# A change to a kernel

A Trainium2 kernel in raw Bass. Each change is traced through the code before it is run; then its result is given, and at the end why.

## The inputs

From the reference program:

~~~python
D_MODEL = 2048
BATCH = 1
SEQ = 256
DEPTH = 2
CHUNK = 64
D_MIX = D_MODEL
N_MIXERS = 4
GROUP_W = D_MIX // N_MIXERS
LRU_HEADS = 4
LRU_BLOCK = GROUP_W // LRU_HEADS
LRU_CONV = 4
LRU_C = 8.0
SCONV_W = 3
GLA_HEADS = 4
GLA_DK = GROUP_W // (2 * GLA_HEADS)
GLA_DV = GROUP_W // GLA_HEADS
GLA_RANK = 16
GLA_TAU = 16.0
ATT_HEADS = 4
ATT_HD = GROUP_W // ATT_HEADS
ATT_PREV_CHUNKS = 8
ATT_BAND = ATT_PREV_CHUNKS + 1
REL_CLIP = 256
N_GROUPS = 4
EXPERTS_PER_GROUP = 4
N_EXPERTS = N_GROUPS * EXPERTS_PER_GROUP
TOP_K = 2
D_EXPERT = D_MODEL // 4
LN_EPS = 1e-5
RMS_EPS = 1e-6
DN_ALPHA = (2 * DEPTH) ** 0.25
DN_BETA = (8 * DEPTH) ** -0.25
IN_SPLITS = (GROUP_W, GROUP_W,
             GROUP_W, GROUP_W, GROUP_W,
             GLA_HEADS * GLA_DK, GLA_HEADS * GLA_DK, GROUP_W, GROUP_W, GLA_RANK,
             GROUP_W, GROUP_W, GROUP_W)
D_IN = sum(IN_SPLITS)
SPLIT_POINTS = tuple(int(p) for p in np.cumsum(IN_SPLITS)[:-1])
~~~

The reference program's inputs, by name, type and shape:

~~~text
x: float32 [1, 256, 2048]
ln0_g: float32 [2048]
ln0_b: float32 [2048]
w_in: float32 [2, 2048, 5648]
conv_a_w: float32 [2, 4, 512]
conv_a_b: float32 [2, 512]
lru_wa: float32 [2, 4, 128, 128]
lru_ba: float32 [2, 512]
lru_wx: float32 [2, 4, 128, 128]
lru_bx: float32 [2, 512]
lru_lam: float32 [2, 512]
conv_b_w: float32 [2, 3, 512]
gla_wa2: float32 [2, 16, 256]
gla_ba2: float32 [2, 256]
gla_norm_w: float32 [2, 512]
att_rel_bias: float32 [2, 4, 513]
w_out: float32 [2, 2048, 2048]
ln1_g: float32 [2, 2048]
ln1_b: float32 [2, 2048]
w_rg: float32 [2, 2048, 4]
b_rg: float32 [2, 4]
w_re: float32 [2, 2048, 16]
b_re: float32 [2, 16]
w_gate: float32 [2, 16, 2048, 512]
w_up: float32 [2, 16, 2048, 512]
w_down: float32 [2, 16, 512, 2048]
ln2_g: float32 [2, 2048]
ln2_b: float32 [2, 2048]
~~~

## The kernel

This version passes the check below. Parts that the changes do not touch are left out, as marked.

~~~python
from contextlib import ExitStack
import itertools
import numpy as np
import concourse.bass as bass
from concourse import mybir
F32 = mybir.dt.float32
F32R = mybir.dt.float32r
I32 = mybir.dt.int32
U32 = mybir.dt.uint32
ALU = mybir.AluOpType
ACT = mybir.ActivationFunctionType
AX = mybir.AxisListType
P = 128
BLK = 32
# ... lines 15 to 23 left out
ROWS = {"conv_a_w": (0, 16), "conv_a_b": (16, 4), "lru_ba": (20, 4), "lru_bx": (24, 4), "lru_lam": (28, 4),
        "conv_b_w": (32, 12), "gla_ba2": (44, 2), "gla_norm_w": (46, 4)}
NROWS = 50
class Signal:
    def __init__(self, sem, per_layer):
        self.sem, self.per_layer = sem, per_layer
    def at(self, layer, k):
        return layer * self.per_layer + k
def trunk(nc, x, ln0_g, ln0_b, w_in, conv_a_w, conv_a_b, lru_wa, lru_ba, lru_wx, lru_bx, lru_lam, conv_b_w,
          gla_wa2, gla_ba2, gla_norm_w, att_rel_bias, w_out, ln1_g, ln1_b, w_rg, b_rg, w_re, b_re,
          w_gate, w_up, w_down, ln2_g, ln2_b, out):
    _, T, D = x.shape
    L, E = w_gate.shape[0], w_gate.shape[1]
    F = w_gate.shape[3]
    KD = D // P
    KF = F // P
    NT = T // P
    CH = 64
    HEADS = 4
    G = w_rg.shape[2]
    NR = G + E
    NB_MAX = 2 * T // BLK + E
    N_IN = len(W_IN)
    N_OUT = D // 512
# ... lines 48 to 50 left out
    SLOTS = 9
    PER_E = 6
    FIXED = 2
    assert NQ % UNITS == 0 and T == 256 and D == 2048 and F == 512
# ... lines 55 to 58 left out
    with ctx:
        def sb(name, shape, dt=F32):
            return ctx.enter_context(nc.sbuf_tensor(name, shape, dt))
        def semaphore(name):
            return ctx.enter_context(nc.semaphore(name))
        def signal(name, per_layer):
            return Signal(semaphore(name), per_layer)
        h = sb("h", [P, NT, D])
        room_at = (nc.sbuf_base + 31) // 32 * 32
        room = sb("room", [P, 184 * KB])
# ... lines 69 to 72 left out
        def area(kib, words):
            return room[:, (96 + kib) * KB:(96 + kib) * KB + words]
        def unit(kib):
            return area(kib, 1024)
# ... lines 77 to 82 left out
        w_hi = [part(f"w_hi_{i}", [P, 4, 512], at) for i, at in enumerate(
# ... lines 84 to 88 left out
        gb_in = late(16, 2 * D).rearrange("p (m n) -> p m n", m=2)
        c_qk, a_qT, b_c = unit(48), unit(48), unit(48)
        c_aT, c_wa2 = area(52, T), area(53, 256)
        c_wca = area(54, KD * 32).rearrange("p (k r) -> p k r", k=KD)
        c_sq, b_p = unit(52), unit(52)
        a_PT = blocks(area(52, HEADS * 384), HEADS)
        c_bcum, c_t1 = area(56, 512), area(58, 512)
        c_rs, b_cv = unit(56), unit(56)
        c_qd, c_ki, c_ke = area(60, 512), area(62, 512), area(64, 512)
        r_g, a_H = unit(60), area(62, 1024)
        r_x, a_kT, b_h = unit(66), unit(66), unit(66)
        r_w = area(70, 1024).rearrange("p (m h j) -> p m h j", m=2, h=HEADS)
        r_d = unit(70)
        c_keT = area(74, 512).rearrange("p (t c) -> p t c", t=NT)
        c_scT = blocks(unit(76), 8)
        a_P = blocks(area(74, HEADS * 384), HEADS)
        c_v, c_g = unit(80), unit(80)
        c_state = area(84, 3 * 256).rearrange("p (n b v) -> p n b v", n=3, b=2)
        a_v = unit(84)
# ... lines 108 to 114 stand in the diff
        wb_sum = area(68, 32)
        lgp = area(82, T)
# ... lines 117 to 123 stand in the diff
        slot_weight = area(51, 4 * BLK + 1)[:, 4 * BLK:4 * BLK + 1]
        wide = area(74, D)
        hmid, sgate, hmT = area(82, P), area(82, 2 * P)[:, P:2 * P], area(87, 2 * P)[:, P:2 * P]
        hot = area(87, NT * BLK).rearrange("p (t s) -> p t s", t=NT)
        block_iota = area(87, 3 * BLK)[:, 2 * BLK:3 * BLK]
        place_iota = area(87, 4 * BLK)[:, 3 * BLK:4 * BLK]
        par_rows = area(60, P)
        ident, ones, before, anti = sb("ident", [P, P]), sb("ones", [P, P]), sb("before", [P, P]), sb("anti", [P, P])
        causal = sb("causal", [P, P])
        par = sb("par", [P, L, NROWS])
        cs, csn = sb("cs", [P, L, 4]), sb("csn", [P, L, 4])
        sp = sb("sp", [P, 4, L * 4])
        lnc = sb("lnc", [P, 1 + 2 * L, 2, KD])
        fold = sb("fold", [P, 32])
        below = sb("below", [P, 4, 4])
        iota = sb("iota", [P, BLK])
        limits = sb("limits", [P, T // BLK - 1])
        slot_of = sb("slot_of", [P, 1])
        stats = sb("stats", [P, NT, 4, 6])
        mv = sb("mv", [P, NT, 2])
        rstd = sb("rstd", [P, NT, 2])
        sums, mean_neg, eps_col = sb("sums", [P, NT, 5]), sb("mean_neg", [P, NT]), sb("eps_col", [P, 1])
        nmax, rsum = sb("nmax", [P, 2, HEADS]), sb("rsum", [P, 2, HEADS])
        blast = sb("blast", [P, 8])
        br = sb("br", [P, NR])
        def small(at, shape):
            n = int(np.prod(shape))
            ap = area(83, 512)[:, at:at + n]
            if len(shape) == 2:
                return ap.rearrange("p (a b) -> p a b", b=shape[1])
            return ap.rearrange("p (a b c) -> p a b c", b=shape[1], c=shape[2])
# ... lines 155 to 162 left out
        ex, top_1 = small(256, (NT, 5)), small(272, (NT, 5, 1))
        gval, wts = small(266, (NT, 1)), small(268, (2, NT, 1))
        M = small(294, (3, NT, 16))
        pos, pos12 = small(390, (NT, 16)), small(422, (2, NT, 1))
# ... lines 167 to 177 stand in the diff
        ps = ctx.enter_context(nc.psum_tensor("ps", [P, 8, 512], F32))
        def banks(b, n):
            return ps[:, b:b + n, :].rearrange("p b n -> p (b n)")
        def w_raw(i):
            return room[:, i * 2048:i * 2048 + 2048].rearrange("p (k n) -> p k n", k=4)
        def slot_words(u):
            at = SLOT_KIB[u % SLOTS] * KB
# ... lines 185 to 189 left out
        w_loaded = [semaphore(f"w_loaded_{i}") for i in range(UNITS)]
        w_rounded, w_split, w_used = (signal(n, NQ) for n in ("w_rounded", "w_split", "w_used"))
        unit_loaded = [semaphore(f"unit_loaded_{s}") for s in range(SLOTS)]
        x_loaded = [[semaphore(f"x_loaded_{t}{i}") for i in range(2)] for t in range(NT)]
        par_loaded, lnc_loaded, lnc0_loaded = semaphore("par_loaded"), semaphore("lnc_loaded"), semaphore("lnc0_loaded")
        mask_ready = signal("mask_ready", 1)
        small_loaded, bias_loaded = signal("small_loaded", 16 * 5), signal("bias_loaded", 16)
        pads_ready = semaphore("pads_ready")
        router_loaded = signal("router_loaded", 16 * 4)
        lru_loaded = signal("lru_loaded", 16 * 2)
        gb_in_loaded = semaphore("gb_in_loaded")
        gb1_loaded = signal("gb1_loaded", 32)
        stored = semaphore("stored")
        consts = semaphore("consts")
        par_T, par_ready = semaphore("par_T"), semaphore("par_ready")
        sp_in, sp_exp, cs_ready = semaphore("sp_in"), semaphore("sp_exp"), semaphore("cs_ready")
        eps_ready = semaphore("eps_ready")
        sc_last, last_added, std_last = (
            signal("sc_last", 4 * NT), signal("last_added", 4 * NT), signal("std_last", NT))
        var_ready, std_ready = semaphore("var_ready"), semaphore("std_ready")
        xn_ready = [semaphore(f"xn_ready_{t}") for t in range(NT)]
        xnT_done, hT_act, hT_dve = (semaphore(n) for n in ("xnT_done", "hT_act", "hT_dve"))
        h_ready = semaphore("h_ready")
        hT_rounded, hT_split = signal("hT_rounded", 5), signal("hT_split", 5)
        z_evac = signal("z_evac", 2 * (N_IN - 1))
        out_first, res_add = signal("out_first", 1), signal("res_add", 2 * N_OUT)
        att_scores, att_max, att_exp, att_prob = (signal(n, 1) for n in ("att_scores", "att_max", "att_exp", "att_prob"))
        att_pT, att_pTs, att_o, att_done = (signal(n, 1) for n in ("att_pT", "att_pTs", "att_o", "att_done"))
        ca_done, ca_evac, la_done, la_abs, la_ln, bc_ready = (
            signal(n, 1) for n in ("ca_done", "ca_evac", "la_done", "la_abs", "la_ln", "bc_ready"))
        exps_ready, qk_ready, sc_zero = (signal(n, 1) for n in ("exps_ready", "qk_ready", "sc_zero"))
        ke_T, ke_evac, gsc_done, gsc_evac = (signal(n, 1) for n in ("ke_T", "ke_evac", "gsc_done", "gsc_evac"))
        kv_done, state_ready, go_done, sq_ready, ms_done, ms_sqrt, rs_done, gla_done = (
            signal(n, 1) for n in ("kv_done", "state_ready", "go_done", "sq_ready", "ms_done", "ms_sqrt", "rs_done",
                                   "gla_done"))
        u_ready, gates_done, gates_free, at_ready, om_ready, mult_ready, lru_done = (
            signal(n, 1) for n in ("u_ready", "gates_done", "gates_free", "at_ready", "om_ready", "mult_ready",
                                   "lru_done"))
        mixb_ready = signal("mixb_ready", 2)
        mix_rounded, mix_split = signal("mix_rounded", 4), signal("mix_split", 4)
        lgp_done, lgp_ready = signal("lgp_done", NT), signal("lgp_ready", NT)
        half_turned, hr_act, hr_dve = signal("half_turned", 4 * NT), signal("hr_act", 6), signal("hr_dve", 2)
        wr_ready, wb_done = signal("wr_ready", 1), signal("wb_done", 1)
# ... lines 233 to 239 stand in the diff
            signal(n, 1) for n in ("first_hot", "first_gathered", "first_rows", "first_turned"))
        hot_ready, xrow_done, xrow_ready, xT_done, xe_ready, gu_done, sg_ready, hm_ready, hmT_done, hmT_ready = (
            semaphore(n) for n in ("hot_ready", "xrow_done", "xrow_ready", "xT_done", "xe_ready", "gu_done",
                                   "sg_ready", "hm_ready", "hmT_done", "hmT_ready"))
        y_done, y_ready, place_ready, sc_done, added = (
            semaphore(n) for n in ("y_done", "y_ready", "place_ready", "sc_done", "added"))
        gu_quarter, y_half = [semaphore(f"gu_quarter_{i}") for i in range(3)], semaphore("y_half")
        block = ctx.enter_context(nc.Block())
        def expert_row(eng, row, e):
            lo, hi = {0: (1, T // BLK), 1: (0, 4096), 2: (0, E - 1), 3: (1, 4096), 4: (E, NB_MAX), 5: (E - 1, 4096)}[row]
# ... lines 250 to 252 left out
        def load_parameters(eng, l):
            for name, ap in (("conv_a_w", conv_a_w), ("conv_b_w", conv_b_w)):
                r0, n = ROWS[name]
                eng.dma_start(par_rows[l * NROWS + r0:l * NROWS + r0 + n, :],
                              ap[l].rearrange("k (b c) -> (k b) c", c=P)).then_inc(par_loaded, 16)
            for name, ap in (("conv_a_b", conv_a_b), ("lru_ba", lru_ba), ("lru_bx", lru_bx), ("lru_lam", lru_lam),
                             ("gla_ba2", gla_ba2), ("gla_norm_w", gla_norm_w)):
                r0, n = ROWS[name]
                eng.dma_start(par_rows[l * NROWS + r0:l * NROWS + r0 + n, :],
                              ap[l].rearrange("(b c) -> b c", c=P)).then_inc(par_loaded, 16)
        @block.sync
        def _(eng):
# ... lines 265 to 275 left out
            def load_entry(l):
                if l:
                    last_block = expert_row(eng, 3, E - 1)
# ... lines 279 to 285 left out
                if l == 0:
                    for v in range(2 * L):
                        for m in range(2):
                            src = ((ln1_g, ln1_b), (ln2_g, ln2_b))[v % 2][m][v // 2]
# ... lines 290 to 298 left out
            def load_vectors(g, b):
                for m, v in enumerate((g, b)):
                    eng.dma_start(gb_in[:, m, :], v.rearrange("(o n) -> o n", o=1).to_broadcast([P, D])
# ... lines 302 to 307 left out
            for l in range(L):
                for m, w in enumerate((lru_wa, lru_wx)):
                    eng.dma_start(r_w[:, m, :, :], w[l].rearrange("h i j -> i h j")).then_inc(lru_loaded.sem, 16)
                for n in range(UNITS, 18):
                    load_quarter(l, n)
                eng.wait_ge(gsc_done.sem, gsc_done.at(l, 1))
                rb = att_rel_bias[l]
# ... lines 315 to 320 stand in the diff
                eng.dma_start(wr[:, :, 0:G], w_rg[l].rearrange("(p k) g -> p k g", k=KD)).then_inc(router_loaded.sem, 16)
                eng.dma_start(wr[:, :, G:NR], w_re[l].rearrange("(p k) g -> p k g", k=KD)).then_inc(router_loaded.sem, 16)
                eng.dma_start(br[:, 0:G], b_rg[l:l + 1].to_broadcast([P, G])).then_inc(router_loaded.sem, 16)
                eng.dma_start(br[:, G:NR], b_re[l:l + 1].to_broadcast([P, E])).then_inc(router_loaded.sem, 16)
# ... lines 325 to 327 left out
                def weights(w, e):
                    if e < FIXED:
                        return w[l, e]
# ... lines 331 to 340 stand in the diff
                        number = expert_row(eng, 2, e)
                    if u >= SLOTS:
                        if u == SLOTS:
                            eng.wait_ge(tab_first.sem, tab_first.at(l, 1))
                        if u == SLOTS or (u - SLOTS) % PER_E == 0:
                            last_block = expert_row(eng, 3, (u - SLOTS) // PER_E)
                        eng.wait_ge((*gu_quarter, gu_done, y_half, y_done)[(u - SLOTS) % PER_E], last_block)
# ... lines 348 to 355 left out
                    if i < 4:
                        for m, w in enumerate((w_gate, w_up)):
                            src = weights(w, e).rearrange("(p k) n -> p k n", k=KD)
                            eng.dma_start(unit_gu(u)[:, m], src[:, 4 * i:4 * i + 4, :]).then_inc(unit_loaded[u % SLOTS], 16)
                    else:
                        src = weights(w_down, e).rearrange("(k p) n -> p k n", p=P)
                        for f in range(2):
                            eng.dma_start(unit_down(u)[:, f, :], src[:, 2 * (i - 4) + f, :]
                                          ).then_inc(unit_loaded[u % SLOTS], 16)
                if l + 1 < L:
                    load_entry(l + 1)
                else:
                    eng.wait_ge(y_done, expert_row(eng, 3, E - 1))
# ... lines 369 to 371 left out
            for i in range(2):
                sl = slice(i * D // 2, (i + 1) * D // 2)
# ... lines 374 to 379 left out
        def _(eng):
            for t in (ident, before, anti):
                eng.memset(t[:], 0.0)
# ... lines 383 to 388 stand in the diff
            eng.affine_select(out=anti[:], in_=anti[:], compare_op=ALU.not_equal, fill=1.0, base=-(P - 1),
                              pattern=[[1, P]], channel_multiplier=1)
            eng.affine_select(out=before[:], in_=before[:], compare_op=ALU.is_ge, fill=1.0, base=0,
# ... lines 392 to 395 left out
                     allow_small_or_imprecise_dtypes=True)
            eng.iota(limits[:], pattern=[[BLK, T // BLK - 1]], base=BLK, channel_multiplier=0,
# ... lines 398 to 404 stand in the diff
            for e in range(FIXED):
                eng.memset(first_key[:, e:e + 1], 1000.0 * (FIXED - e))
# ... lines 407 to 427 left out
        def _(eng):
# ... lines 429 to 466 left out
            for m, v in enumerate((ln0_g, ln0_b)):
# ... lines 468 to 475 left out
            for l in range(L):
# ... lines 477 to 514 left out
                for m, (dst, name) in enumerate(((r_r, "lru_ba"), (r_i, "lru_bx"))):
                    for b in range(4):
                        col = ROWS[name][0] + b
                        last = eng.activation(dst[:, b * T:b * T + T], banks(4 + 2 * m, 2)[:, b * T:b * T + T],
# ... lines 519 to 541 left out
                eng.activation(c_sq, banks(4, 2), ACT.Square).then_inc(sq_ready.sem, 1)
                eng.wait_ge(ms_done.sem, ms_done.at(l, 1))
                eng.activation(c_rs, banks(6, 2), ACT.Identity, bias=RMS_EPS, scale=1.0 / P)
# ... lines 545 to 566 left out
                eng.activation(mixT[:, 12:16, :].rearrange("p k t -> p (k t)"), banks(4, 2), ACT.Copy
# ... lines 568 to 591 left out
                def by_features(t):
                    eng.activation(h_k[:, t], h[:, t, :].rearrange("a (p k) -> a k p", k=KD), ACT.Copy
                                   ).then_inc(hk_ready.sem, 1)
# ... lines 595 to 612 left out
                with eng.Fori(0, nb) as j:
# ... lines 614 to 623 left out
                    eng.activation(y_hi[:], ps[:, 2, :], ACT.Identity, scale=slot_weight).then_inc(y_ready, 1)
# ... lines 625 to 640 left out
        def _(eng):
# ... lines 642 to 655 left out
            def keep_busy(n, bank):
                for _ in range(n):
                    eng.matmul(ps[:, bank, 0:P], ones[:], ident[:], start=True, stop=True)
# ... lines 659 to 665 left out
            for l in range(L):
                def project(s, first, end, between=None):
# ... lines 668 to 670 left out
                    for q in range(first, end):
# ... lines 672 to 674 left out
                        for ks, o in itertools.product(parts, range(2 if name in TOKEN_MAJOR else 4)):
                            if s == 0 and o == 0:
                                eng.wait_ge(hT_split.sem, hT_split.at(l, q + 2 if q else ks[0] // 2 + 1))
                            for k in ks:
                                kk = 4 * q + k
                                hi, lo = w_hi[n % 4][:, k, :], w_lo[n % UNITS][:, k, :]
                                for j, (x_, w_) in enumerate(((hT_hi, hi), (hT_hi, lo), (hT_lo, hi))):
# ... lines 682 to 693 left out
                if l == 0:
                    eng.wait_ge(par_loaded, 16 * 8 * L)
                    eng.transpose(ps[:, 6, 0:L * NROWS], par_rows[0:L * NROWS, :], ident[0:L * NROWS, 0:L * NROWS]
                                  ).then_inc(par_T, 1)
                eng.wait_ge(small_loaded.sem, small_loaded.at(l, 80))
                for k in range(KD):
                    c = 32 * (k % 4)
                    last = eng.matmul(ps[c:c + 32, 4, 0:T], c_wca[:, k, :], hT[:, k, :], start=(k < 4), stop=(k >= KD - 4),
                                      tile_position=(0, c))
# ... lines 703 to 711 left out
                for b in range(2):
                    for t in range(NT):
                        last = eng.transpose(ps[:, 6, t * 256 + b * P:t * 256 + b * P + P],
                                             c_ke[:, b * T + t * P:b * T + t * P + P], ident[:])
                last.then_inc(ke_T.sem, 1)
                for par_ in range(2):
                    for b in range(2):
                        r0 = par_ * 64
                        for t in range(NT):
                            c0 = b * T + t * P
                            last = eng.matmul(ps[:, 4 + par_, (b * NT + t) * P:(b * NT + t) * P + P],
                                              c_ki[r0:r0 + 64, c0:c0 + P], c_qd[r0:r0 + 64, c0:c0 + P],
# ... lines 724 to 731 left out
                for m in range(2):
                    for b in range(4):
                        last = eng.matmul(banks(4 + 2 * m, 2)[:, b * T:b * T + T], r_w[:, m, b, :],
# ... lines 735 to 740 left out
                for n in range(3):
                    r0 = (n % 2) * CH
                    for b in range(2):
                        last = eng.matmul(ps[:, 4 + n, b * 256:b * 256 + 256],
                                          c_keT[r0:r0 + CH, n // 2, b * P:b * P + P],
                                          vv[r0:r0 + CH, n // 2, b * 256:b * 256 + 256], start=True, stop=True)
# ... lines 747 to 749 left out
                def gla_head(hd):
                    b, r0 = hd // 2, (hd % 2) * 64
                    for t in range(NT):
# ... lines 753 to 755 left out
                        for n in (2 * t, 2 * t + 1):
                            if n:
                                o0 = b * T + n * CH
                                last = eng.matmul(ps[:, 4 + hd % 2, o0:o0 + CH], c_state[r0:r0 + 64, n - 1, b, :],
                                                  c_qd[r0:r0 + 64, b * T + n * CH:b * T + n * CH + CH],
# ... lines 761 to 787 left out
                for hd in range(HEADS):
                    for c in range(3):
                        last = eng.transpose(ps[:, 4 + hd, c * P:c * P + P], a_P[:, hd, c * P:c * P + P], ident[:])
# ... lines 791 to 803 left out
                def turn_half(t):
                    eng.wait_ge(xn_ready[t], 2 * l + 2)
                    for b in range(4):
                        for k in range(4):
                            last = eng.transpose(ps[:, 4 - 4 * t + b, k * P:k * P + P], h[:, t, 4 * b + k:D:KD], ident[:])
                        last.then_inc(half_turned.sem, 1)
                def router(t):
# ... lines 811 to 813 left out
                    for k in range(KD):
                        c = 32 * (k % 4)
                        last = eng.matmul(ps[c:c + 32, 4, t * P:t * P + P], wr[:, k, :], hT_r[:, k, t * P:t * P + P],
                                          start=(k < 4), stop=(k >= KD - 4), tile_position=(0, c))
# ... lines 818 to 821 left out
                for c in range(N_OUT):
# ... lines 823 to 828 left out
                    def half(q, t):
# ... lines 830 to 832 left out
                        for k in range(4):
                            hi, lo = w_hi[n % 4][:, k, :], w_lo[n % UNITS][:, k, :]
                            for j, (m, w) in enumerate(((mix_hi[k0], hi), (mix_hi[k0], lo), (mix_lo[k0], hi))):
# ... lines 836 to 855 left out
                        eng.wait_ge(wr_ready.sem, wr_ready.at(l, 1))
                        eng.matmul(ps[:, 7, 0:NR], ones[:], wb_sum[:, 0:NR], start=True, stop=True).then_inc(wb_done.sem, 1)
                eng.wait_ge(fold_ready, 1)
# ... lines 859 to 871 stand in the diff
                        for c in range(4):
                            r0 = BLK * c
                            last = eng.matmul(ps[r0:r0 + BLK, 3, :], hot[:, t, :],
                                              h_k[:, t, 4 * c:4 * c + 4, :],
                                              start=(t == 0), stop=(t == NT - 1), tile_position=(0, r0))
                    last.then_inc(done, 1)
                def turn_rows(ready, count, done):
                    eng.wait_ge(ready, count)
                    for q in range(4):
                        last = eng.transpose(ps[:, 3, q * P:q * P + P], xrow[:, q * P:q * P + P], ident[:])
                    last.then_inc(done, 1)
                def scatter_rows(bank, c, t):
                    r0 = BLK * c
                    for i, y in enumerate((y_hi, y_lo)):
                        last = eng.matmul(ps[:, bank, :], place[r0:r0 + BLK, t * P:t * P + P], y[r0:r0 + BLK, :],
                                          start=(i == 0), stop=(i == 1), tile_position=(r0, 0))
                    return last
                def scatter(g, t):
# ... lines 890 to 892 left out
                    for c in range(4):
                        r0 = BLK * c
                        eng.wait_ge(added, g * 8 + 4 * t + c + 13)
                        scatter_rows(4 + c, c, t).then_inc(sc_done, 1)
                def place_block(g):
                    eng.wait_ge(weighed_ready, g + 1)
                    for t in range(NT):
                        for c in range(4):
                            r0 = BLK * c
                            last = eng.matmul(ps[r0:r0 + BLK, 1, P + t * P:P + t * P + P], marked[:, t, :], ident[:],
                                              start=True, stop=True, tile_position=(0, r0))
                    for t in range(NT):
                        for c in range(4):
                            r0 = BLK * c
# ... lines 907 to 916 stand in the diff
                        loaded(u)
                        for k in range(4):
                            x0 = (4 * k + i) * BLK
                            for c in range(4):
                                r0 = BLK * c
                                last = eng.matmul(ps[r0:r0 + BLK, 0, 0:2 * P], xe[:, x0:x0 + BLK],
                                                  unit_gu(u)[:, :, k, c * P:c * P + P],
                                                  start=(i == 0 and k == 0), stop=(i == 3 and k == 3), tile_position=(0, r0))
                        if i < 3:
                            last.then_inc(gu_quarter[i], 1)
                    last.then_inc(gu_done, 1)
                    gather(hot_ready, g + 1, xrow_done)
                    scatter(g, 0)
                    eng.wait_ge(hm_ready, g + 1)
                    eng.transpose(ps[:, 1, 0:P], hmid, ident[:]).then_inc(hmT_done, 1)
                    turn_rows(xrow_ready, g + 1, xT_done)
                    eng.wait_ge(hmT_ready, g + 1)
                    for f in range(KF):
                        u = first_unit + 4 + f // 2
                        if f % 2 == 0:
                            loaded(u)
                        for c in range(4):
                            r0 = BLK * c
                            last = eng.matmul(ps[r0:r0 + BLK, 2, :], hmT[:, BLK * f:BLK * f + BLK],
                                              unit_down(u)[:, f % 2, c * 512:c * 512 + 512],
                                              start=(f == 0), stop=(f == KF - 1), tile_position=(0, r0))
                        if f == 1:
                            last.then_inc(y_half, 1)
                            scatter(g, 1)
                            place_block(g)
                    last.then_inc(y_done, 1)
                eng.wait_ge(hk_ready.sem, hk_ready.at(l, NT))
                gather(first_hot.sem, first_hot.at(l, 1), first_gathered.sem)
# ... lines 950 to 965 stand in the diff
                    for c in range(4):
                        r0 = BLK * c
# ... lines 968 to 970 left out
                if l + 1 < L:
                    eng.wait_ge(last_added.sem, last_added.at(l, 4 * NT))
                    keep_busy(4, 0)
# ... lines 974 to 976 left out
        def _(eng):
            def tt(o, a, b, op):
                return eng.tensor_tensor(o, a, b, op)
            def ts(o, a, s1, s2, op0, op1=None):
                return eng.tensor_scalar(o, a, s1, s2, op0, op1) if op1 is not None else eng.tensor_scalar(o, a, s1, None, op0)
            def split_w(l, n):
                eng.wait_ge(w_rounded.sem, w_rounded.at(l, n + 1))
                tt(w_lo[n % UNITS][:], w_raw(n % UNITS), w_hi[n % 4][:].bitcast(F32), ALU.subtract
# ... lines 985 to 990 left out
            def normalize(n, t):
# ... lines 992 to 994 left out
                ts(h[:, t, :], h[:, t, :], mv[:, t, 0:1], rstd[:, t, 1:2], ALU.subtract, ALU.mult).then_inc(xn_ready[t], 1)
# ... lines 996 to 1001 left out
            def entry(l):
                def rest(q, k0=0):
                    eng.wait_ge(hT_rounded.sem, hT_rounded.at(l, q + 2 if q else k0 // 2 + 1))
                    k = slice(4 * q + k0, 4 * q + (4 if q else k0 + 2))
                    tt(hT_lo[:, k, :], hT[:, k, :], hT_hi[:, k, :].bitcast(F32), ALU.subtract).then_inc(hT_split.sem, 1)
# ... lines 1007 to 1062 left out
            eng.tensor_reduce(fold[:], ident[:].rearrange("p (c n) -> p n c", c=4), AX.X, ALU.add).then_inc(fold_ready, 1)
            eng.drain()
            tt(t32[:, 0].rearrange("p t e -> p (t e)"), fold[:], iota[:], ALU.mult)
            eng.drain()
            eng.tensor_reduce(slot_of[:], t32[:, 0].rearrange("p t e -> p (t e)"), AX.X, ALU.add)
            for l in range(L):
# ... lines 1069 to 1092 left out
                eng.scalar_tensor_tensor(c_t1, c_bcum, 0.0, c_t1, ALU.min, ALU.subtract)
# ... lines 1094 to 1099 left out
                tt(c_t1.rearrange("p (n c) -> p n c", c=CH), bc3[:, :, CH - 1:CH].to_broadcast([P, 8, CH]), bc3,
                   ALU.subtract).then_inc(bc_ready.sem, 1)
# ... lines 1102 to 1123 left out
                mask = causal[:].bitcast(U32).rearrange("p (o t) -> p o t", o=1).to_broadcast([P, 4, P])
# ... lines 1125 to 1173 left out
                tt(c_rs, c_rs, banks(4, 2), ALU.mult).then_inc(rs_done.sem, 1)
# ... lines 1175 to 1184 left out
                eng.tensor_reduce(nmax[:, 0, :], ps[:, 4:8, 0:P], AX.X, ALU.max, negate=True)
                eng.tensor_reduce(nmax[:, 1, :], ps[:, 4:8, P:384], AX.X, ALU.max, negate=True).then_inc(att_max.sem, 1)
# ... lines 1187 to 1198 left out
                def rest_mix(n, k):
                    eng.wait_ge(mix_rounded.sem, mix_rounded.at(l, n))
                    tt(mix_lo[k][:], mixT[:, k:k + 4, :], mix_hi[k][:].bitcast(F32), ALU.subtract
# ... lines 1202 to 1235 left out
                for c in range(N_OUT - 1):
# ... lines 1237 to 1242 left out
                    if c == 0:
# ... lines 1244 to 1246 left out
                        gain, shift_ = (lnc[:, 2 * l + 1, i, :].rearrange("p (k o) -> p k o", o=1).to_broadcast([P, KD, 32])
# ... lines 1248 to 1251 left out
                        eng.tensor_reduce(wb_sum, wb.rearrange("p k n -> p n k"), AX.X, ALU.add).then_inc(wr_ready.sem, 1)
# ... lines 1253 to 1262 left out
                normalize(2 * l + 1, 1)
                for b in range(1, 4, 2):
                    eng.wait_ge(half_turned.sem, half_turned.at(l, 4 + b + 1))
# ... lines 1266 to 1272 stand in the diff
                eng.drain()
                pairs = [P, NT * 5, 4, 4]
                rows4 = lg.rearrange("p t r e -> p (t r) e")
                others = rows4.rearrange("p r (o j) -> p r o j", o=1).to_broadcast(pairs)
                own = rows4.rearrange("p r (i o) -> p r i o", o=1).to_broadcast(pairs)
# ... lines 1278 to 1281 left out
                tt(equal_, equal_, below[:].rearrange("p (o i) j -> p o i j", o=1).to_broadcast(pairs), ALU.mult)
# ... lines 1283 to 1285 left out
                eng.tensor_reduce(rank.rearrange("p t r i -> p (t r) i"), above_, AX.X, ALU.add)
# ... lines 1287 to 1289 left out
                group = sel[:, :, 0, :].rearrange("p t (g o) -> p t g o", o=1).to_broadcast([P, NT, G, 4])
                picks = [M[:, i].rearrange("p t (g e) -> p t g e", g=G) for i in range(3)]
# ... lines 1292 to 1294 left out
                eng.tensor_reduce(top_1, lg, AX.X, ALU.max)
                eng.drain()
                tt(gap, picks[1], picks[0], ALU.subtract)
                tt(ex[:, :, 0:4], lg[:, :, 0, :], top_1[:, :, 0, :].to_broadcast([P, NT, 4]), ALU.subtract)
# ... lines 1299 to 1301 left out
                eng.tensor_reduce(ex[:, :, 4:5], gap.rearrange("p t g e -> p t (g e)"), AX.X, ALU.add).then_inc(ex_in.sem, 1)
                eng.wait_ge(ranks_done.sem, ranks_done.at(l, 1))
                counts = ps[:, 1, 0:NT * 16].rearrange("p (t e) -> p t e", t=NT)
                tt(hot, iota[:].rearrange("p (o s) -> p o s", o=1).to_broadcast([P, NT, BLK]),
# ... lines 1306 to 1315 stand in the diff
                eng.drain()
                eng.tensor_reduce(total[:, 0, :], tab[:, 0, :], AX.X, ALU.add)
                eng.tensor_copy(tab[:, 1, 0:1], carry[:])
                tt(tab[:, 1, 1:2], tab[:, 0, 0:1], carry[:], ALU.add)
                eng.drain()
                eng.tensor_copy(tabi[:, 0:2, 0:FIXED], tab[:, 0:2, 0:FIXED])
                tt(tabi[:, 3, 0:FIXED], tab[:, 0, 0:FIXED], tab[:, 1, 0:FIXED], ALU.add)
                eng.tensor_copy(tabi[:, 4, 0:1], total[:, 0, :])
                eng.scalar_tensor_tensor(tabi[:, 5, 0:1], total[:, 0, :], 1.0, carry[:], ALU.subtract, ALU.add
                                         ).then_inc(tab_first.sem, 1)
                tt(sorted_by, key.rearrange("p (o n) -> p o n", o=1).to_broadcast([P, 16, 16]),
# ... lines 1327 to 1333 stand in the diff
                    x4 = xe.rearrange("p (q c s) -> p q c s", q=4, c=4)
                    eng.wait_ge(done, count)
                    tt(x4, ps[:, 3, :].rearrange("p (q c s) -> p q c s", q=4, c=4), g_, ALU.mult)
# ... lines 1337 to 1339 left out
                eng.tensor_reduce(tab[:, 1, :], sorted_blocks, AX.X, ALU.add)
                eng.drain()
                eng.scalar_tensor_tensor(pos, tab[:, 1:2, :].to_broadcast([P, NT, 16]), float(BLK), counts, ALU.mult, ALU.add)
# ... lines 1343 to 1355 stand in the diff
                    eng.drain()
                    tt(hot, hot_2[:, 0], hot_2[:, 1], ALU.add).then_inc(hot_ready, 1)
                    ts(block_iota, block_iota, float(BLK), None, ALU.add)
                    eng.drain()
                def rest(g):
                    eng.wait_ge(y_ready, g + 1)
                    eng.scalar_tensor_tensor(y_lo[:], ps[:, 2, :], slot_weight, y_hi[:].bitcast(F32), ALU.mult, ALU.subtract
                                             ).then_inc(y_rest, 1)
                def weigh():
                    slots(place_iota)
# ... lines 1366 to 1372 stand in the diff
                eng.wait_ge(first_gathered.sem, first_gathered.at(l, 1))
                mark()
                eng.wait_ge(ex_ready.sem, ex_ready.at(l, 1))
                eng.tensor_reduce(gval, ex[:, :, 0:4], AX.X, ALU.add)
                ts(wts[:, 1], ex[:, :, 4:5], 1.0, None, ALU.add)
                eng.drain()
                eng.scalar_tensor_tensor(gval, gval, ALPHA, wts[:, 1], ALU.mult, ALU.mult)
                eng.drain()
                eng.reciprocal(wts[:, 0], gval)
                eng.drain()
                tt(wts[:, 1], wts[:, 0], ex[:, :, 4:5], ALU.mult)
                def add_block(g, t):
                    for c in range(4):
                        eng.wait_ge(sc_done, g * 8 + 4 * t + c + 1)
                        sl = h[:, t, c * 512:c * 512 + 512]
                        tt(sl, sl, ps[:, 4 + c, :], ALU.add).then_inc(added, 1)
# ... lines 1389 to 1400 stand in the diff
                tt(carry[:], carry[:], total[:, 0, :], ALU.add)
                eng.tensor_reduce(expert_at, sorted_by, AX.X, ALU.add)
                eng.tensor_copy(tab[:, 2, :], iota[:, 0:16])
                eng.drain()
                tt(sorted_by, expert_at.rearrange("p (o n) -> p o n", o=1).to_broadcast([P, 16, 16]),
# ... lines 1406 to 1412 stand in the diff
                       sorted_by.rearrange("p (o n) e -> p o n e", o=1).to_broadcast([P, n, 16, 16]), ALU.mult)
                    eng.drain()
                    eng.tensor_reduce(tabf[:, r0:r1], table_by[:, 0:n], AX.X, ALU.add)
                    eng.drain()
                eng.tensor_copy(tabi[:, 0:3, FIXED:], tabf[:, :, FIXED:])
                tt(tabi[:, 3, FIXED:], tabf[:, 0, FIXED:], tabf[:, 1, FIXED:], ALU.add).then_inc(tab_ready.sem, 1)
                with eng.Fori(0, nb - 1) as j:
# ... lines 1420 to 1439 left out
                if l + 1 < L:
                    for t in range(NT):
# ... lines 1442 to 1448 left out
                        last_ = tt(w_lo[0][:, 2 * t:2 * t + 2], w_raw(0)[:, 2 * t:2 * t + 2],
                                   w_hi[0][:, 2 * t:2 * t + 2].bitcast(F32), ALU.subtract)
# ... lines 1451 to 1454 left out
            for t in range(NT):
# ... lines 1456 to 1459 left out
                for i in range(1 + t):
                    sl = slice(i * D // (1 + t), (i + 1) * D // (1 + t))
                    eng.scalar_tensor_tensor(h[:, t, sl], h[:, t, sl], rstd[:, t, 1:2], gb_in[:, 1, sl], ALU.mult, ALU.add
                                             ).then_inc(h_ready, 1)
_INS = ['x', 'ln0_g', 'ln0_b', 'w_in', 'conv_a_w', 'conv_a_b', 'lru_wa', 'lru_ba', 'lru_wx', 'lru_bx', 'lru_lam',
        'conv_b_w', 'gla_wa2', 'gla_ba2', 'gla_norm_w', 'att_rel_bias', 'w_out', 'ln1_g', 'ln1_b', 'w_rg', 'b_rg',
# ... lines 1466 to 1481 left out
~~~

## The check

Each version is built for the chip and then run in the instruction-level simulator with its race detector on. The run must end, and the outputs must be finite and agree with the reference within bounds. A version can fail by a data race, a semaphore race, a deadlock, NaN or inf, wrong values, a read of memory that it has not written, or a refusal by the build. The simulator fills memory that was never written with NaN and refuses most reads of bytes that still belong to an earlier tile.

## Change 1, to the kernel above

~~~diff
--- before.py
+++ after.py
@@ -108,7 +108,6 @@
         mix_at = {8: (80, 84), 0: (70, 74), 12: (0, 4), 4: (8, 12)}
         mix_hi = {k: part(f"mix_hi_{k}", [P, 4, T], arena_at + a * 1024) for k, (a, _) in mix_at.items()}
         mix_lo = {k: part(f"mix_lo_{k}", [P, 4, T], arena_at + b * 1024) for k, (_, b) in mix_at.items()}
-        gain_1 = area(56, D)
         wr = area(64, KD * 32).rearrange("p (k n) -> p k n", k=KD)
         hT_r = area(48, KD * T).rearrange("p (k t) -> p k t", k=KD)
         wb = area(66, KD * 32).rearrange("p (k n) -> p k n", k=KD)
@@ -117,7 +116,6 @@
         h_k = area(66, NT * D).rearrange("p (t k q) -> p t k q", t=NT, k=KD)
         xrow, xe = area(64, 512), area(85, 512)
         y_hi, y_lo = part("y_hi", [P, 512], arena_at + 48 * 1024), part("y_lo", [P, 512], arena_at + 52 * 1024)
-        shift_rows = area(54, 512)
         place = part("place", [P, T], arena_at + 50 * 1024)
         marked, weighed = (area(51, 4 * BLK)[:, i * NT * BLK:(i + 1) * NT * BLK].rearrange("p (t s) -> p t s", t=NT)
                            for i in range(2))
@@ -167,11 +165,12 @@
         tab = small(426, (3, 16))
         total = small(474, (1, 1))
         key, expert_at, tabf = small(475, (1, 16))[:, 0, :], small(491, (1, 16))[:, 0, :], small(294, (3, 16))
-        sorted_by, sorted_blocks = small(0, (16, 16)), area(52, 256).rearrange("p (e n) -> p e n", e=16)
+        sorted_by, sorted_blocks = small(0, (16, 16)), area(60, 256).rearrange("p (e n) -> p e n", e=16)
         table_by = area(54, 512).rearrange("p (r e n) -> p r e n", r=2, e=16)
-        t32 = sb("t32", [P, 2, NT, 16])
-        hot_2 = sb("hot_2", [P, 2, NT, BLK])
-        over = sb("over", [P, 16, T // BLK - 1])
+        t32 = area(56, 64).rearrange("p (m t e) -> p m t e", m=2, t=NT)
+        hot_2 = area(57, 4 * BLK).rearrange("p (m t s) -> p m t s", m=2, t=NT)
+        over = area(58, 16 * (T // BLK - 1)).rearrange("p (e n) -> p e n", e=16)
+        norm_rows = sb("norm_rows", [P, 512])
         carry = sb("carry", [P, 1])
         tabi = sb("tabi", [P, 6, 16], I32)
         first_key = sb("first_key", [P, 16])
@@ -233,7 +232,7 @@
         fold_ready = semaphore("fold_ready")
         logits_done, ex_in, ex_ready, m_ready, ranks_done, tab_ready = (
             signal(n, 1) for n in ("logits_done", "ex_in", "ex_ready", "m_ready", "ranks_done", "tab_ready"))
-        rows_zero, hk_ready = signal("rows_zero", 1), signal("hk_ready", NT)
+        rows_zero, gain_spread, hk_ready = semaphore("rows_zero"), signal("gain_spread", 1), signal("hk_ready", NT)
         weighed_ready, place_done, y_rest = semaphore("weighed_ready"), semaphore("place_done"), semaphore("y_rest")
         tab_first = signal("tab_first", 1)
         first_hot, first_gathered, first_rows, first_turned = (
@@ -315,6 +314,9 @@
                 src = bass.AP(tensor=rb.tensor, offset=rb.offset + P + 1,
                               ap=[[1, P], [att_rel_bias.shape[2], HEADS], [1, T]])
                 eng.dma_start(blocks(a_H, HEADS), src).then_inc(bias_loaded.sem, 16)
+                eng.wait_ge(rows_zero, 1)
+                for i, v in enumerate((ln1_b, ln1_g)):
+                    eng.dma_start(norm_rows[i:P:BLK, :], v[l].rearrange("(c n) -> c n", c=4)).then_inc(gb1_loaded.sem, 16)
                 for n in range(18, 40):
                     load_quarter(l, n)
                 eng.wait_ge(att_pT.sem, att_pT.at(l, 1))
@@ -331,10 +333,6 @@
                     return w.rearrange("l e a b -> (l e) a b")[bass.ds(l * E + number, 1)].rearrange("o a b -> (o a) b")
                 for u in range(PER_E * E):
                     e, i = u // PER_E, u % PER_E
-                    if u == SLOTS:
-                        eng.wait_ge(rows_zero.sem, rows_zero.at(l, 1))
-                        eng.dma_start(gain_1, ln1_g[l:l + 1].to_broadcast([P, D])).then_inc(gb1_loaded.sem, 16)
-                        eng.dma_start(shift_rows[0:P:BLK, :], ln1_b[l].rearrange("(c n) -> c n", c=4)).then_inc(gb1_loaded.sem, 16)
                     if e == FIXED and i == 0:
                         eng.wait_ge(tab_ready.sem, tab_ready.at(l, 1))
                     if e >= FIXED and i == 0:
@@ -383,6 +381,7 @@
             eng.memset(causal[:], 1.0)
             eng.memset(ones[:], 1.0)
             eng.memset(carry[:], 0.0)
+            eng.memset(norm_rows[:], 0.0)
             eng.drain()
             eng.affine_select(out=ident[:], in_=ident[:], compare_op=ALU.not_equal, fill=1.0, base=0,
                               pattern=[[-1, P]], channel_multiplier=1)
@@ -398,7 +397,7 @@
                      allow_small_or_imprecise_dtypes=True)
             eng.iota(first_key[:], pattern=[[-1, 16]], base=15, channel_multiplier=0,
                      allow_small_or_imprecise_dtypes=True)
-            eng.memset(below[:], 1.0)
+            eng.memset(below[:], 1.0).then_inc(rows_zero, 1)
             eng.drain()
             eng.affine_select(out=below[:], in_=below[:], compare_op=ALU.is_gt, fill=0.0, base=0,
                               pattern=[[1, 4], [-1, 4]], channel_multiplier=0)
@@ -859,13 +858,19 @@
                 router(0)
                 turn_half(1)
                 router(1).then_inc(logits_done.sem, 1)
-                keep_busy(8, 7)
+                def spread_gain(c):
+                    r0 = BLK * c
+                    return eng.matmul(ps[:, 4 + c, :], ident[r0:r0 + BLK, r0 + 1:r0 + 2].to_broadcast([BLK, P]),
+                                      norm_rows[r0:r0 + BLK, :], start=True, stop=True, tile_position=(r0, 0))
+                eng.wait_ge(gb1_loaded.sem, gb1_loaded.at(l, 32))
+                for c in (2, 3, 0):
+                    spread_gain(c)
                 eng.wait_ge(m_ready.sem, m_ready.at(l, 1))
                 eng.matmul(ps[:, 1, 0:32], before[:], M[:, 2], start=True, stop=False)
                 eng.matmul(ps[:, 1, 16:32], ones[:], M[:, 2, 0, :], start=False, stop=False)
                 eng.matmul(ps[:, 1, 32:48], ones[:], M[:, 2, 0, :], start=False, stop=False)
                 eng.matmul(ps[:, 1, 32:48], ones[:], M[:, 2, 1, :], start=False, stop=True).then_inc(ranks_done.sem, 1)
-                keep_busy(4, 7)
+                spread_gain(1).then_inc(gain_spread.sem, 1)
                 def gather(ready, count, done):
                     eng.wait_ge(ready, count)
                     for t in range(NT):
@@ -907,10 +912,10 @@
                             last = eng.matmul(ps[r0:r0 + BLK, 1, P + T:P + T + 1], weighed[:, t, :], ones[:, 0:1],
                                               start=(t == 0), stop=(t == 1), tile_position=(0, r0))
                     last.then_inc(place_done, 1)
-                def expert_block(g, first_unit, period):
+                def expert_block(g, first_unit):
                     def loaded(u):
                         per_layer = len(range(u % SLOTS, PER_E * E, SLOTS))
-                        eng.wait_ge(unit_loaded[u % SLOTS], period * 64 + 32 * (per_layer * l + u // SLOTS + 1))
+                        eng.wait_ge(unit_loaded[u % SLOTS], 32 * (per_layer * l + u // SLOTS + 1))
                     eng.wait_ge(xe_ready, g + 1)
                     for i in range(4):
                         u = first_unit + i
@@ -950,16 +955,12 @@
                 eng.wait_ge(tab_first.sem, tab_first.at(l, 1))
                 g0, nb = expert_row(eng, 1, 0), expert_row(eng, 4, 0)
                 turn_rows(first_rows.sem, first_rows.at(l, 1), first_turned.sem)
-                def expert(e, first_unit, period):
-                    if first_unit == PER_E * FIXED:
+                for e in range(E):
+                    if e == FIXED:
                         eng.wait_ge(tab_ready.sem, tab_ready.at(l, 1))
                     n, g1 = expert_row(eng, 0, e), expert_row(eng, 1, e)
                     with eng.Fori(0, n) as j:
-                        expert_block(g1 + j, first_unit, period)
-                with eng.Fori(0, E // 3) as period:
-                    for i in range(3):
-                        expert(period * 3 + i, PER_E * i, period)
-                expert(E - 1, PER_E * (E - 1), 0)
+                        expert_block(g1 + j, PER_E * e)
                 eng.wait_ge(place_ready, g0 + nb + l + 1)
                 eng.wait_ge(y_rest, g0 + nb + 1)
                 for t in range(NT):
@@ -1266,7 +1267,6 @@
                     eng.tensor_copy(hT_r[:, 4 * b:4 * b + 4, P:T], ps[:, b, :].rearrange("p (k t) -> p k t", k=4)
                                     ).then_inc(hr_dve.sem, 1)
                 eng.wait_ge(lgp_done.sem, lgp_done.at(l, NT))
-                eng.memset(shift_rows, 0.0).then_inc(rows_zero.sem, 1)
                 eng.wait_ge(logits_done.sem, logits_done.at(l, 1))
                 tt(lg.rearrange("p t r e -> p t (r e)"), ps[:, 5, 0:NT * NR].rearrange("p (t n) -> p t n", t=NT),
                    br[:].rearrange("p (o n) -> p o n", o=1).to_broadcast([P, NT, NR]), ALU.add)
@@ -1306,10 +1306,10 @@
                    counts[:, :, 0:1].to_broadcast([P, NT, BLK]), ALU.is_equal)
                 eng.drain()
                 tt(hot, hot, M[:, 2, :, 0:1].to_broadcast([P, NT, BLK]), ALU.mult).then_inc(first_hot.sem, 1)
-                tt(over[:], ps[:, 1, 32:48].rearrange("p (e o) -> p e o", o=1).to_broadcast([P, 16, T // BLK - 1]),
+                tt(over, ps[:, 1, 32:48].rearrange("p (e o) -> p e o", o=1).to_broadcast([P, 16, T // BLK - 1]),
                    limits[:].rearrange("p (o n) -> p o n", o=1).to_broadcast([P, 16, T // BLK - 1]), ALU.is_gt)
                 eng.drain()
-                eng.tensor_reduce(tab[:, 0, :], over[:], AX.X, ALU.add)
+                eng.tensor_reduce(tab[:, 0, :], over, AX.X, ALU.add)
                 eng.drain()
                 eng.scalar_tensor_tensor(key, tab[:, 0, :], 16.0, first_key[:], ALU.mult, ALU.add)
                 ts(tab[:, 0, :], tab[:, 0, :], 1.0, None, ALU.add)
@@ -1327,7 +1327,10 @@
                    key.rearrange("p (e o) -> p e o", o=1).to_broadcast([P, 16, 16]), ALU.is_gt)
                 eng.drain()
                 tt(sorted_blocks, sorted_by, tab[:, 0:1, :].to_broadcast([P, 16, 16]), ALU.mult)
-                eng.drain()
+                eng.wait_ge(gb1_loaded.sem, gb1_loaded.at(l, 32))
+                eng.tensor_copy(y_hi[:], norm_rows[:])
+                eng.drain()
+                tt(y_lo[:], norm_rows[:], y_hi[:].bitcast(F32), ALU.subtract)
                 def take_rows(done, count):
                     g_, b_ = (lnc[:, 2 * l + 1, i, :].rearrange("p (c q o) -> p q c o", q=4, o=1).to_broadcast([P, 4, 4, BLK])
                               for i in range(2))
@@ -1343,13 +1346,13 @@
                 ts(block_iota, iota[:], float(BLK), None, ALU.add)
                 eng.tensor_copy(place_iota, iota[:])
                 eng.drain()
-                tt(t32[:], M[:, 0:2], pos.rearrange("p (o t) e -> p o t e", o=1).to_broadcast([P, 2, NT, 16]), ALU.mult)
+                tt(t32, M[:, 0:2], pos.rearrange("p (o t) e -> p o t e", o=1).to_broadcast([P, 2, NT, 16]), ALU.mult)
                 ts(tab[:, 1, :], tab[:, 1, :], carry[:], None, ALU.add)
                 eng.drain()
-                eng.tensor_reduce(pos12, t32[:], AX.X, ALU.add)
+                eng.tensor_reduce(pos12, t32, AX.X, ALU.add)
                 eng.drain()
                 def slots(iota_):
-                    return tt(hot_2[:], iota_.rearrange("p (o u s) -> p o u s", o=1, u=1).to_broadcast([P, 2, NT, BLK]),
+                    return tt(hot_2, iota_.rearrange("p (o u s) -> p o u s", o=1, u=1).to_broadcast([P, 2, NT, BLK]),
                               pos12.to_broadcast([P, 2, NT, BLK]), ALU.is_equal)
                 def mark():
                     slots(block_iota)
@@ -1366,7 +1369,7 @@
                     eng.drain()
                     tt(marked, hot_2[:, 0], hot_2[:, 1], ALU.add)
                     eng.drain()
-                    tt(hot_2[:], hot_2[:], wts.to_broadcast([P, 2, NT, BLK]), ALU.mult)
+                    tt(hot_2, hot_2, wts.to_broadcast([P, 2, NT, BLK]), ALU.mult)
                     ts(place_iota, place_iota, float(BLK), None, ALU.add)
                     eng.drain()
                     tt(weighed, hot_2[:, 0], hot_2[:, 1], ALU.add).then_inc(weighed_ready, 1)
@@ -1389,12 +1392,10 @@
                 def hidden(g):
                     eng.wait_ge(sg_ready, g + 1)
                     tt(hmid, sgate, ps[:, 0, P:2 * P], ALU.mult).then_inc(hm_ready, 1)
-                eng.wait_ge(gb1_loaded.sem, gb1_loaded.at(l, 32))
+                eng.wait_ge(gain_spread.sem, gain_spread.at(l, 1))
                 eng.wait_ge(hk_ready.sem, hk_ready.at(l, NT))
-                tt(h[:, 0, :], h[:, 0, :], gain_1, ALU.mult)
-                eng.tensor_copy(y_hi[:], shift_rows)
-                eng.drain()
-                tt(y_lo[:], shift_rows, y_hi[:].bitcast(F32), ALU.subtract)
+                for t in range(NT):
+                    tt(h[:, t, :], h[:, t, :], banks(4, 4), ALU.mult)
                 ts(place[:], slot_of[:].to_broadcast([P, T]), 0.0, None, ALU.is_equal).then_inc(place_ready, 1)
                 eng.wait_ge(tab_first.sem, tab_first.at(l, 1))
                 g0, nb = expert_row(eng, 1, 0), expert_row(eng, 4, 0)
@@ -1406,7 +1407,6 @@
                    iota[:, 0:16].rearrange("p (e o) -> p e o", o=1).to_broadcast([P, 16, 16]), ALU.is_equal)
                 eng.drain()
                 hidden(g0)
-                tt(h[:, 1, :], h[:, 1, :], gain_1, ALU.mult)
                 for r0, r1 in ((0, 2), (2, 3)):
                     n = r1 - r0
                     tt(table_by[:, 0:n], tab[:, r0:r1].rearrange("p r (o e) -> p r o e", o=1).to_broadcast([P, n, 16, 16]),
~~~

### Trace

1. The diff in order.
- `gain_1` (area 56, 2048 words, KiB 56..63) goes.
- `shift_rows` (area 54) goes.
- `sorted_blocks` moves from area 52 to area 60 (256 words). `t32`, `hot_2`, `over` become areas 56, 57, 58. `norm_rows` [128,512] is a new SBUF tensor.
- `rows_zero` becomes a plain semaphore; `gain_spread` is new.
- Sync: waits `rows_zero`, two DMAs into `norm_rows[i:P:BLK]`, +32 on `gb1_loaded` per layer, placed after the bias DMA. The old loads at `u == SLOTS` go.
- Pool: memset `norm_rows`; the `below` memset increments `rows_zero`.
- PE: `keep_busy` on bank 7 is replaced by `spread_gain` into banks 6, 7, 4, then 5.
- PE: the `Fori` over expert periods is unrolled.
- DVE: the `shift_rows` memset goes; `y_hi`/`y_lo` are written earlier, from `norm_rows`; both tokens' gain multiplies read `banks(4, 4)`.

2. Sizes. Unit is KiB per partition (KB apparently 256 words, since `area(kib, 1024)` spans 4 KiB). `t32` is 64 words at 56 KiB; `hot_2` 128 words at 57; `over` 16*7=112 words at 58; `sorted_blocks` 256 words at 60. None overlap. Removed SBUF tensors: 256+512+448=1216 bytes. Added: 2048 bytes. Growth is 832 bytes.
Total: `h` 16 KiB and `room` 184 KiB make 200 KiB = 204800. Named tensors: ident, ones, before, anti, causal 5*512=2560; par 2*50*4=400; cs, csn 64; sp 128; lnc 5*2*16*4=640; fold 128; below 64; iota 128; limits 28; slot_of 4; stats 2*24*4=192; mv, rstd 32; sums 40, mean_neg 8, eps 4; nmax, rsum 64; blast 32; br 80; carry 4; tabi 384; first_key 64; norm_rows 2048. Sum: 2560+400+64+128+640=3792; +128+64+128+28+4=4144; +192+32+52+64+32+80=4596; +4+384+64+2048=7096. With padding to 32 bytes perhaps 7400. 204800+7400=212200, against about 208 KiB. The Trainium skill gives about 208 KiB usable after the descriptor scratch. Printed tensors leave roughly 800 bytes; lines 69 to 72 and others are left out, though these appear to be room parts. It fits on the printed lines.

3. Early use of `t32`. The setup code on DVE does `tt(t32[:, 0]..., fold[:], iota[:])`: now area 56, i.e. room KiB 152. At that time, who else uses area 56? `par_rows` is area 60, 128 words, loaded at the start; not 56. `gb_in = late(16, 2*D)` may sit elsewhere; the layout of `late` is left out. `c_bcum` is at 56, written by later layer-0 stages. `c_rs`, `b_cv` are at 56 as well. Is `t32` read before a later write from another engine? `slot_of` reduce is the last DVE reader; `c_bcum` is consumed in DVE's `scalar_tensor_tensor(c_t1, c_bcum, ...)`; its writer is left out. If ACT writes `c_bcum`, it must follow some DVE signal; projections in layer 0 need `hT_split`, whose DVE instructions come in `entry(l)`. Whether entry(0) lies before line 1063 is left out. The writer is not printed, so no fault is shown.

4. In-layer use of area 56..61. Users: `c_rs`/`b_cv` done in the mixers; `r_g, a_H` at 60..65; `hT_r` at 48 holds KD*T=4096 words = 48..63. So `over` at 58, `t32`, `hot_2`, `sorted_blocks` overlay `hT_r`, read by the PE router. Does DVE write before router(1) ends? `over` is written after `wait_ge(logits_done...)`, and `router(1).then_inc(logits_done.sem, 1)` is the last matmul; matmuls complete in order, so all `hT_r` reads are done. `sorted_blocks`, `t32`, `hot_2` come later on DVE. This closes. `wide`, area 74, is apart. `y_hi` at 48..49 and `y_lo` at 52..53 also overlay `hT_r`, now written after `tab_first`, hence after `logits_done`. The old `sorted_blocks` at 52 collides with `y_lo`; that is why it moved to 60, and `table_by` sits at 54..55. Closed.

5. Weight units in areas 48..63? Expert unit slots `SLOT_KIB` are left out. The old `gain_1` occupied 56..63 and was live past slot `SLOTS`, as were `y_hi` and `table_by`, so slots that cover 56..63 before `gain_1` was consumed in old layer l could not exist; later units reuse the same 9 slots. `hot_2` now lives there through the whole expert loop (in `weigh` and `mark`). With slots static and first nine units loaded before `gain_1`'s DMA, no slot covers 56..63. Closed.
At the next layer `load_entry(l+1)` may load into `c_wca` (54..55) and `c_wa2` (53); it waits the last block. `hot_2` last readers are `mark`/`weigh` for the last block, which feed `y_done` through place. Extra `mark` writes could trail; `gb_in` may lie there, but `late` is not printed. Where last-block marking happens is left out, too.

6. `norm_rows` DMA. `norm_rows[i:P:BLK]` gives rows i, 32+i, 64+i, 96+i: shape [4,512], source `(c n)` with n=512. i=0 is beta, i=1 gamma. Pool's memset precedes an `eng.drain()` and `below`'s memset then increments `rows_zero` to 1. Drain lies between, so the zeros land first. Sync waits 1. Layer 1 overwrites rows: previous readers are DVE's copies and PE `spread_gain` of layer 0. Sync before layer 1's DMA waits `gsc_done.at(1,1)`, from PE in layer 1, after `spread_gain` on the same in-order PE. DVE readers of layer 0 come before DVE's layer 0 tail, and PE's layer-1 scores need DVE data. Closed. `gb1_loaded` per layer 32: value 32(l+1), both DMAs counted, layer 1's cannot start before layer 0's waits passed. Good.

7. `gb1_loaded` was earlier also waited on by something unseen? `lines 1420 to 1439` are unseen; the count per layer is unchanged.

8. `spread_gain` operands. lhsT is `ident[r0:r0+32, r0+1:r0+2].to_broadcast([32,128])`: column with a one at row r0+1. Output [128,512] = row r0+1 of `norm_rows` = gamma chunk c, on every partition. The stationary has step 0. fp32 matmul: moving `norm_rows` F32 512 columns; 2 KiB bank. Other fp32 matmuls run with F32 operands here, such as `ps[:,7,0:NR]`. Products by 1 and sums of zeros are exact; fp32 multiplication by 1.0 keeps gamma as fp32 passes allow. tile_position (r0,0), row size 32, column 128: same form as `scatter_rows`. Different row tiles write different banks 4+c, meeting the PSUM page's row-tile warning.

9. PSUM banks 6, 7, 4, 5 at that point. Router writes bank 4 (`lgp`), logits go to bank 5 [0:40]. `turn_half(1)` writes banks 4-4+b = 0..3; turn_half(0) writes 4..7, read into `hT_r`. PE writes 6 and 7 then 4 after router(1), which needs `hT_r` of all halves through `hr_act`/`hr_dve` presumably; turn_half(0) banks were evacuated before router(0), since it reads hT_r. Bank 4 holds `lgp` partials, evacuated to `lgp` and used by router's fold into bank 5; `logits_done` follows that, so reads of bank 4 are over. Bank 5 holds logits, read by DVE's `lg` tt after `logits_done`. `spread_gain(1)` comes after `wait_ge(m_ready)`; `m_ready` is by DVE after `lg`. So bank 5 is read out. Is bank 7 `wb_done` result read by ACT/DVE? It is used for `br`, before the logits. Closed: c order (2,3,0) then 1 fits this.

10. DVE reads `banks(4, 4)` [128, 2048] after `gain_spread`: last matmul's increment, in order. `h` multiply has one PSUM input. `hk_ready` waits for ACT's reads of h in `by_features`. `add_block` scatter into banks 4+c waits `added >= g*8+4t+c+13`, g=0 t=0 c=0: 13. Who supplies `added` before DVE finishes reading bank 4? Does the scatter for g=0 overwrite banks 4..7 before both multiplies? `scatter` begins in `expert_block` with lines 890..892 left out; `place_ready` is incremented after the multiplies on DVE and PE's scatter must wait for place, which is written from `place_ready`. Threshold 13 for block 0 exceeds initial 0: scatter in block g handles g-1, say g=-... For g=0 `scatter(0,0)` needs added 13..16, so the printed lines imply twelve to sixteen increments earlier by the beta add; `added` comes from DVE after `place_ready`. Closed via DVE order. Beta is scattered through `y_hi`/`y_lo` with `place` = (slot_of==0): row 0 of each 32. Gamma sits in row 1, `slot_of` 1, weight zero; `y_hi` for row 1 is finite. Good.

11. `y_hi` early write: readers before? Previous layer's scatter is complete by then. `y_hi` is rewritten by ACT in block 0 after `gu`; ACT waits unseen, as earlier `place_ready` or sc. The old write sat before `place_ready` too. `place` at area 50, `slot_weight` and `marked` at 51 are unchanged. DVE `tensor_copy(y_hi)` then drain then `y_lo`. The removed drain after `sorted_blocks` is replaced by the one after the copy, before its reduce. Good. At this moment DVE waits `gb1_loaded`, sent long before: Sync reaches it at the mixers. No cycle.

12. Unrolled experts. Old: expert period*3+i with unit 6i, period*64 added: 18 units over 9 slots = 2 loads*32. New formula: `32*(per_layer*l + u//SLOTS + 1)`, u=6e+i; u=18 gives u//9=2: 96, equal to 64+32. u=95: slot 5, per_layer 11, 95//9=10, so 11*32. Correct. `e == FIXED` waits `tab_ready` before `expert_row`; old waited at first_unit 12 in every period. `g1 + j` as before. Registers for 16 rows were the same kind in Sync, which is unrolled.

13. Forecast. The riskiest access is DVE's `banks(4, 4)` read against later PE scatters, closed by `place_ready` and `added` order; next is the start-up `t32` in area 56, whose neighbours are left out. No printed line yields a fault, so a pass is expected, with some doubt on space and the start-up overlay.

Verdict before the run: it passes the check (chance of passing: 66 in 100).

### Result

The version passed the check.

## Why change 1 passed

A near version read memory that it had not written, or went out of bounds:

~~~text
RuntimeError: Attempt to read data for sbuf tensor room (id: 7) accessed memory that's potentially conflicting with
  - y_lo_70 (line 72, 
~~~

From that version to this one:

~~~diff
--- before.py
+++ after.py
@@ -166,5 +166,5 @@
         total = small(474, (1, 1))
         key, expert_at, tabf = small(475, (1, 16))[:, 0, :], small(491, (1, 16))[:, 0, :], small(294, (3, 16))
-        sorted_by, sorted_blocks = small(0, (16, 16)), area(52, 256).rearrange("p (e n) -> p e n", e=16)
+        sorted_by, sorted_blocks = small(0, (16, 16)), area(60, 256).rearrange("p (e n) -> p e n", e=16)
         table_by = area(54, 512).rearrange("p (r e n) -> p r e n", r=2, e=16)
         t32 = area(56, 64).rearrange("p (m t e) -> p m t e", m=2, t=NT)
~~~

The easiest place to break was the early write of `y_lo`. Change 1 moves `tt(y_lo[:], norm_rows[:], y_hi[:].bitcast(F32), ALU.subtract)` ahead of `eng.tensor_reduce(tab[:, 1, :], sorted_blocks, AX.X, ALU.add)`, while `sorted_blocks` is still live. `y_lo` starts at `arena_at + 52 * 1024` and has 512 words, KiB 52 to 53. `sorted_blocks` has 256 words, and at `area(52, 256)` it would lie inside those bytes.

The line that keeps it right is `area(60, 256)`: KiB 60 is clear of `y_hi` (48 to 49), `y_lo`, `table_by` (54 to 55), `t32` (56), `hot_2` (57) and `over` (58).

The near version differs only in that line. Its message says a read of `room` met bytes potentially conflicting with `y_lo`; the message names no instruction, but by the code the reader is the `tensor_reduce` of `sorted_blocks`, the only printed read of the one view that differs. The rule, that most reads of bytes now held by another tensor are refused, comes from the check and the message. In the kernel before the change, area 52 was safe because `y_lo` was written after that reduce. By the code, the reduce in the near version would sum split residues instead of block counts on a chip too (not run).

The trace in hindsight. The forecast was right. Step 4 decided it: it gave `y_lo` KiB 52 to 53, saw that the old `sorted_blocks` at 52 collides, and said "that is why it moved to 60", which the near version's message bears out. One inference in step 10 is false: the beta add cannot supply the first `added` counts, because `add_block` waits for `sc_done`, which the scatter increments only after its own wait for `added` of 13 or more, and twelve would not pass that wait; the source of those counts is not printed. Step 10's conclusion stands on `place_ready`, which DVE increments after both gain multiplies. Step 2 rested on a guessed padding and on left-out lines; the pass settles that the build found room. Step 3's start-up use of `t32`, step 9's evacuation of the turned halves, step 10's `added` count and step 11's ACT wait before rewriting `y_hi` also rested on left-out lines. The pass settles that no fault showed there in the simulator.

To carry over. When a change writes a buffer earlier, list every view over the same bytes that is still to be read after the new write, with nothing writing it again first, and check that each has been moved elsewhere.
